# A change to a kernel

A Trainium2 kernel in raw Bass. Each change is traced through the code before it is run; then its result is given, and at the end why.

## The inputs

From the reference program:

~~~python
D_MODEL = 1024
BATCH = 1
SEQ = 256
DEPTH = 1
MEM_LEN = 256
MOBA_HEADS = 8
MOBA_HEAD_DIM = 64
MOBA_BLOCK = 256
MOBA_TOPK = 3
FOX_HEADS = 8
FOX_HEAD_DIM = 64
MEM_HEADS = 4
MEM_HEAD_DIM = 128
Q_BLOCK = 128
ROPE_THETA = 500000.0
ROPE_FRACTION_DIV = 4
N_BRANCHES = 3
D_FF = ((-((-8 * D_MODEL) // 3)) + 255) // 256 * 256
NORM_EPS = 1e-6
MOBA_WIDTH = MOBA_HEADS * MOBA_HEAD_DIM
FOX_WIDTH = FOX_HEADS * FOX_HEAD_DIM
MEM_WIDTH = MEM_HEADS * MEM_HEAD_DIM
IN_SIZES = (MOBA_WIDTH,) * 3 + (FOX_WIDTH,) * 3 + (FOX_HEADS, MEM_WIDTH) + (D_MODEL,) * N_BRANCHES
D_IN = sum(IN_SIZES)
DEPTH_2 = 2
N_MIXERS = 4
N_HEADS = 8
HEAD_DIM = D_MODEL // N_HEADS
ROPE_THETA_2 = 10000.0
HG_CHUNK = 64
DA_HALF = HEAD_DIM // 2
NSA_GROUPS = 2
NSA_HPG = N_HEADS // NSA_GROUPS
CMP_BLOCK = 32
CMP_STRIDE = 16
SLC_BLOCK = 64
SLC_TOPK = 16
WINDOW = 512
NSA_Q_BLOCK = 64
D_FF_2 = 2816
N_EXPERTS = 8
TOP_K = 2
D_FF_EXPERT = 3584
MOE_BLOCK = 128
LN_EPS = 1e-5
NEG = -1e30
FORCE = 1e9
def setup_inputs(seed=0):
    out = dict(first_inputs(seed))
    for name, value in second_inputs(seed + 1).items():
        if name != "x":
            out[name + "_2"] = value
    return out
def setup_inputs(seed=0):
    import zlib
    import numpy as np
    out = dict(_drawn_inputs(seed))
    spreads = {}
    factors = {'g_q_moba': 3.436,
     'g_k_moba': 3.294,
     'g_q_fox': 2.888,
     'g_k_fox': 3.195,
     'g_q_mem': 7.426,
     'g_k_mem': 5.38,
     'g_mem': 3.672,
     'hg_lb_2': 8.0,
     'hg_norm_g_2': 8.0,
     'da_norm_g_2': 8.0}
    for name, (base, spread) in spreads.items():
        noise = np.random.default_rng([zlib.crc32(name.encode()), seed]).standard_normal(out[name].shape)
        drawn = base * np.exp(spread * noise) if base else spread * noise
        out[name] = jnp.asarray(drawn.astype(out[name].dtype))
    for name, factor in factors.items():
        out[name] = (out[name] * factor).astype(out[name].dtype)
    return out
~~~

## The kernel

This version passes the check below. Parts that the changes do not touch are left out, as marked.

~~~python
import math
from contextlib import ExitStack
import numpy as np
import concourse.bass as bass
from concourse import mybir
F32 = mybir.dt.float32
FR = mybir.dt.float32r
U16 = mybir.dt.uint16
BF16 = mybir.dt.bfloat16
ALU = mybir.AluOpType
ACT = mybir.ActivationFunctionType
AX = mybir.AxisListType
D = 1024
S = 256
# ... lines 15 to 31 left out
C_ID = 0
C_TRIU = 128
C_CAUS = 256
# ... lines 35 to 40 left out
C_KEEP = C_LEV
C_END = 2112
V_MIX, V_MEM, V_FFN, V_LNG, V_LNB, V_QF, V_KF, V_QC, V_KC, V_LB = 0, 8, 16, 24, 56, 88, 89, 90, 91, 92
# ... lines 44 to 50 left out
        same = (r[:, None] // (2 * b)) == (r[None, :] // (2 * b))
# ... lines 52 to 71 left out
        self.e, self.own, self.n, self.seen = e, own, 0, {}
    def wait_ge(self, s, v):
        if v > 0 and self.seen.get(s.name, 0) < v:
            self.seen[s.name] = v
            self.e.wait_ge(s, v)
# ... lines 77 to 80 left out
class Banks:
# ... lines 82 to 84 left out
        self.full, self.out, self.last = {}, {}, [None] * 8
    def put(self, name, b, full=None, out=None):
        if full is None:
            self.n_full[b] += 1
            full = (self.s_full[b], self.n_full[b])
        if out is None:
            self.n_out[b] += 1
            out = (self.s_out[b], self.n_out[b])
        self.full[name], self.out[name], self.last[b] = full, out, out
        return full[0]
def build(nc, I, table, out):
    ctx = ExitStack()
    with ctx:
        def sb(name, shape, dt=F32):
            return ctx.enter_context(nc.sbuf_tensor(name, shape, dt))
        ring = sb("ring", [128, NSLOT, 4096])
        H = sb("H", [128, 2, D])
        XH = sb("XH", [128, 8, S], FR)
        XL = sb("XL", [128, 8, S], FR)
        HH, HL = (x[:, :, :].rearrange("p a n -> p (a n)").rearrange("p (t d) -> p t d", t=2) for x in (XH, XL))
        CT = sb("CT", [128, C_KEEP])
        with ExitStack() as part:
            LEVM = part.enter_context(nc.sbuf_tensor("LEVM", [128, 1024], U16))
        PO = sb("PO", [128, 2, CAP], FR)
        POT = sb("POT", [128, 2, 128], FR)
# ... lines 110 to 116 stand in the diff
        LAMB = sb("LAMB", [128, 256])
        BFG = sb("BFG", [128, 8])
        WFG = sb("WFG", [128, 8, 8])
        WRT = sb("WRT", [128, 8, 8])
        W8 = [sb(f"W8{i}", [128, 8, 8], FR) for i in range(4)]
        CNT = sb("CNT", [1, 1], mybir.dt.int32)
        EID = sb("EID", [1, 8], mybir.dt.int32)
        MH = sb("MH", [128, 8])
        SM = sb("SM", [128, 1008])
        WHB = [sb(f"WHB{i}", [128, 2048], FR) for i in range(2)]
        WLB = [sb(f"WLB{i}", [128, 2048], FR) for i in range(2)]
        with ExitStack() as part:
            AR1 = part.enter_context(nc.sbuf_tensor("AR1", [128, 18 * 1024], F32))
            YH = part.enter_context(nc.sbuf_tensor("YH", [128, 4, S], FR))
            YL = part.enter_context(nc.sbuf_tensor("YL", [128, 4, S], FR))
        with ExitStack() as part:
            AR2 = part.enter_context(nc.sbuf_tensor("AR2", [128, 19 * 1024], F32))
        with ExitStack() as part:
            AR3 = part.enter_context(nc.sbuf_tensor("AR3", [128, 16128], F32))
        with ExitStack() as part:
            def pt(name, shape, dt=F32):
                return part.enter_context(nc.sbuf_tensor(name, shape, dt))
# ... lines 139 to 154 left out
        P8 = ctx.enter_context(nc.psum_tensor("PS", [128, 4096], F32))
        PS = [P8[:, 512 * b:512 * b + 512] for b in range(8)]
        def sem(name):
            return ctx.enter_context(nc.semaphore(name))
        s_ring = [sem(f"s_ring{i}") for i in range(NSLOT + 1)]
        s_full = [sem(f"s_full{i}") for i in range(8)]
        s_out = [sem(f"s_out{i}") for i in range(8)]
        s_hi, s_lo, s_used = sem("s_hi"), sem("s_lo"), sem("s_used")
        s_colh, s_cols = sem("s_colh"), sem("s_cols")
        s_ms, s_rs, s_z, s_za = sem("s_ms"), sem("s_rs"), sem("s_z"), sem("s_za")
        s_ssq, s_ss1, s_sq = sem("s_ssq"), sem("s_ss1"), sem("s_sq")
        s_gn, s_rope = sem("s_gn"), sem("s_rope")
        s_tanh, s_mgp, s_mg = sem("s_tanh"), sem("s_mgp"), sem("s_mg")
# ... lines 168 to 174 stand in the diff
        s_ed, s_ee, s_qs, s_ks, s_lv, s_stt, s_vv = (sem(n) for n in ("s_ed", "s_ee", "s_qs", "s_ks", "s_lv", "s_stt", "s_vv"))
        s_gth, s_gg, s_ggp, s_osq, s_od = (sem(n) for n in ("s_gth", "s_gg", "s_ggp", "s_osq", "s_od"))
        s_lam, s_lme, s_rx, s_ru, s_mix, s_dsq, s_doo = (sem(n) for n in ("s_lam", "s_lme", "s_rx", "s_ru", "s_mix", "s_dsq", "s_doo"))
        s_hh, s_hl, s_rt, s_rte, s_mk, s_one, s_most, s_pos, s_gw = (sem(n) for n in ("s_hh", "s_hl", "s_rt", "s_rte", "s_mk", "s_one", "s_most", "s_pos", "s_gw"))
        s_po, s_eh, s_el, s_pot, s_zh, s_zl, s_add, s_h8 = (sem(n) for n in ("s_po", "s_eh", "s_el", "s_pot", "s_zh", "s_zl", "s_add", "s_h8"))
        s_pe, s_act, s_dve, s_pool = sem("s_pe"), sem("s_act"), sem("s_dve"), sem("s_pool")
        o_p2, o_mm, o_mv, o_act, o_dve = sem("o_p2"), sem("o_mm"), sem("o_mv"), sem("o_act"), sem("o_dve")
        o_w = [sem(f"o_w{i}") for i in range(3)]
        banks = Banks(s_full, s_out)
        T = {}
        ident = CT[:, C_ID:C_ID + 128]
        triu = CT[:, C_TRIU:C_TRIU + 128]
        sm_at = [0]
        def sm(n):
            sm_at[0] += n
            assert sm_at[0] <= 1008
            return SM[:, sm_at[0] - n:sm_at[0]]
        def ar(area, at, a, n):
            return area[:, at:at + a * n].rearrange("p (a n) -> p a n", a=a)
        def cols(name, c0, c1):
# ... lines 195 to 235 left out
        FIRST = {}
# ... lines 237 to 265 left out
        MEMR = ar(AR1, 0, 2, D)
        TMPB = ar(AR1, 2048, 2, D)
        TMPA = ar(AR1, 6144, 2, D)
        LEVS = AR1[:, 4096:5120]
        GATE = [ar(AR1, 2048, 2, D), ar(AR1, 0, 2, D), ar(AR1, 0, 2, D)]
        MRG = ar(AR1, 4096, 2, D)
        QT = {n: ar(AR1, 6144 + 1024 * i, 4, S) for i, n in enumerate(("qm", "km", "qf", "kf", "qc", "kc"))}
        VR = {n: ar(AR1, 12288 + 1024 * i, 2, 512) for i, n in enumerate(("vm", "vf", "vc"))}
        XN = ar(AR1, 15360, 2, 512)
        SQ = ar(AR1, 16384, 2, 512)
# ... lines 276 to 284 stand in the diff
            RV[name], RR[name] = sm(2), sm(2)
            for tt in range(2):
                RV[name, tt], RR[name, tt] = RV[name][:, tt:tt + 1], RR[name][:, tt:tt + 1]
        ITEMS = ["kc", "vc", "qc", "qm", "km", "vm", "g20", "g21", "b2", "qf", "kf", "vf", "g00", "g01", "b0", "g10", "g11", "b1", "o0", "o1"]
        AT = {n: i for i, n in enumerate(ITEMS)}
        Q_KINDS = ["kc", "qc", "qm", "km", "qf", "kf"]
        HEADS = {"kc": 4, "qc": 4, "qm": 8, "km": 8, "qf": 8, "kf": 8}
        GAIN_COL = {"kc": V_KC, "qc": V_QC, "qf": V_QF, "kf": V_KF}
        GAIN_ROW = {"qm": 0, "km": 1}
        UNIT = {(n, tt): 2 * i + tt for i, n in enumerate(Q_KINDS) for tt in range(2)}
        SSU, SS8 = {}, {}
        for i, n in enumerate(Q_KINDS):
            for tt in range(2):
                nh = HEADS[n]
                if i < 2:
                    SS8[i, tt] = sm(8), sm(8), sm(8)
# ... lines 301 to 306 left out
        for s, at in enumerate([("km", 0), ("km", 2), ("vm", 0), ("vm", 2), ("g20", 0), ("g20", 2)]):
# ... lines 308 to 310 left out
        for s, at in enumerate([("g00", 0), ("g00", 2), ("g01", 0), ("g01", 2), ("b0", 0), ("b0", 2), ("g10", 0), ("g10", 1), ("g10", 2), ("g10", 3)]):
# ... lines 312 to 314 left out
        QK = {"c": ("qc", "kc"), "m": ("qm", "km"), "f": ("qf", "kf")}
# ... lines 316 to 318 left out
        for a in KINDS:
            base = sm(2 * NH[a])
            for h in range(NH[a]):
                RSUM[a, h] = base[:, 2 * h:2 * h + 2]
# ... lines 323 to 329 stand in the diff
        def head_width(a):
            if a == "c":
# ... lines 332 to 341 left out
        def pe_program(e):
# ... lines 343 to 347 left out
            def next_piece(name, key):
# ... lines 349 to 353 left out
                _, hi, lo = piece(k)
# ... lines 355 to 359 left out
            def turn4(b, src, name, **kw):
                for j in range(3):
                    e.transpose(PS[b][:, 128 * j:128 * j + 128], src[:, 128 * j:128 * j + 128], ident)
                e.transpose(PS[b][:, 384:512], src[:, 384:512], ident).then_inc(banks.put(name, b, **kw), 1)
            def columns(name, src, bs, ready, ln=False, tts=(0, 1), free=None, halves=(0, 1)):
                for tt in tts:
                    T["xfree", name, tt] = free or (s_used, at[0])
                    for half in halves:
# ... lines 368 to 374 left out
                        t.then_inc(banks.put(("cols", name, j), b, out=None if ln else (s_cols, col_at(name, tt, half))), 1)
            def need_columns(name, kt, tt=1):
                pe.wait_ge(s_cols, col_at(name, tt, kt // 4))
            def project(item, name, key, x, bs, after=lambda q: None):
                for q in range(4):
                    hi, lo, used = next_piece(name, key)
                    for tt, b in enumerate(bs):
# ... lines 382 to 392 left out
                        elif q == 3:
                            t.then_inc(banks.put(("p", item, 0), b), 1)
# ... lines 395 to 417 left out
            def project_halves(items, name, x, bss, middle, between):
                k0 = at[0]
                at[0] += 8
                for half in range(2):
                    if half:
                        middle()
                    for a in range(2):
                        for b_ in range(2):
# ... lines 426 to 429 left out
                            for q in (2 * half, 2 * half + 1):
# ... lines 431 to 434 left out
                                _, hi, lo = piece(k)
# ... lines 436 to 441 left out
                            if half and tt == 0:
                                t.then_inc(banks.put(("p", items[c], 0), b), 1)
                            elif half:
                                t.then_inc(s_used, 4)
# ... lines 446 to 448 left out
            def narrow(b, name, x, wh, wl, stage):
                room(b)
                for kt in range(8):
                    need_columns(x, kt)
                    t = mm3(PS[b][0:8, 0:256], wh[:, kt, :], wl[:, kt, :], XH[:, kt, :], XL[:, kt, :], kt == 0, kt == 7)
                t.then_inc(banks.put((name, 0), b), 1)
                room(b)
                e.transpose(PS[b][:, 256:264], stage[:, 0:128], ident[0:8, 0:8])
                e.transpose(PS[b][:, 264:272], stage[:, 128:256], ident[0:8, 0:8]).then_inc(banks.put((name, 1), b), 1)
# ... lines 458 to 464 left out
            def head_step(a, s):
                nh, blocks = NH[a], head_width(a)[2]
                if 1 <= s <= nh:
                    h = s - 1
                    room(3)
                    pe.wait_ge(*banks.out["sc", a, h])
# ... lines 471 to 473 left out
                    t.then_inc(banks.put(("pt", a, h), 3), 1)
                if 2 <= s <= nh + 1:
# ... lines 476 to 487 left out
                    if h == nh - 1:
                        for q in range(2):
                            banks.put(("av", a, q), 4 + q, full=(s_pv, HEAD0[a] + nh))
# ... lines 491 to 514 stand in the diff
                    b = 2 + half
                    room(b)
                    for q in range(2):
# ... lines 518 to 520 left out
                            j = 2 * half + c
                            t = e.transpose(PS[b][:, 256 * c + 128 * tt:256 * c + 128 * tt + 128], YR[:, tt, 128 * j:128 * j + 128], ident)
                    t.then_inc(banks.put(("yt", a, half), b), 1)
# ... lines 524 to 541 stand in the diff
                    if q == 1 and m in Q_KINDS:
                        unit_turn(m, 0)
                    if q == 3 and m in Q_KINDS:
# ... lines 545 to 574 left out
            pe.wait_ge(s_tab, 16)
            e.transpose(PS[0][:, 0:128], VS[:, 0:128], ident).then_inc(banks.put("vt", 0), 1)
# ... lines 577 to 731 left out
            def level(i):
# ... lines 733 to 741 left out
                for n, (s_t, t_t) in enumerate([(0, 1)] if b2 == 128 else [(0, 0), (1, 1)]):
                    for g in range(2):
# ... lines 744 to 748 left out
                        t.then_inc(banks.put(("lv", i, n, g), b), 1)
# ... lines 750 to 763 left out
            for tt in range(2):
                for g in range(2):
# ... lines 766 to 783 left out
                    t.then_inc(banks.put(("ho", tt, g), b), 1)
            columns("ho", OR, (4, 5, 6, 7), lambda tt, half: pe.wait_ge(s_od, 2 * tt + half + 1))
            project_rows(("ho0", "ho1"), "hg_w_out_2", (0, 512), "ho", ((0, 1), (6, 7)), then_columns("ln0", (2, 3, 0, 1), True, "ho1"))
            feed_forward(1, ("ffn_w_gate_2", "ffn_w_up_2", "ffn_w_down_2"), "ln0",
                         second=lambda: columns("ln0", LZ, (2, 3, 0, 1), normed("ln0"), ln=True, tts=(1,), free=(s_used, FIRST["F2"])))
# ... lines 789 to 794 left out
            def da_score(h):
                for tt in range(2):
                    pe.wait_ge(*banks.out["t", f"dq{h // 4}", tt])
# ... lines 798 to 808 stand in the diff
                room(b)
                pe.wait_ge(s_mix, h + 1)
                for j in range(3):
                    t = e.transpose(PS[b][:, 128 * j:128 * j + 128], DP[h % 3][0][:, 128 * j:128 * j + 128], ident)
                t.then_inc(banks.put(("dpt", h), b), 1)
# ... lines 814 to 849 left out
            def heads_columns(half):
                columns("do", OD, (2, 2, 3, 3), lambda tt, h: pe.wait_ge(s_doo, 2 * h + tt + 1), free=(s_used, FIRST["M"] - 8), halves=(half,))
# ... lines 852 to 863 left out
            e.matmul(PS[4][:, 16:24], ONES_M, MK[:, 1, :], start=False, stop=True).then_inc(banks.put("cnt", 4), 1)
# ... lines 865 to 1041 left out
        def act_program(e):
            a = Stream(e, s_act)
            at = [0]
            def split_to(k):
                while at[0] <= min(k, NP - 1):
# ... lines 1047 to 1049 left out
                    src, hi, _ = piece(n)
                    a.wait_ge(s_ring[SLOT[i]], 16 * (USE[i] + 1))
                    a.wait_ge(s_used, AFTER[n] + 1)
                    if n in FRESH:
                        a.wait_ge(*banks.full[FRESH[n]])
                    e.activation(hi, src, ACT.Copy).then_inc(s_hi, 1)
# ... lines 1056 to 1059 left out
            def column_halves(name, scale=None, tts=(0, 1), halves=(0, 1)):
                for tt in tts:
                    a.wait_ge(*T["xfree", name, tt])
                    for half in halves:
                        j = 2 * tt + half
                        a.wait_ge(*banks.full["cols", name, j])
                        ps = PS[banks_of[name][j]].rearrange("p (a n) -> p a n", a=4)
                        x = XH[:, 4 * half:4 * half + 4, 128 * tt:128 * tt + 128]
                        if scale is None:
                            e.activation(x, ps, ACT.Copy).then_inc(s_colh, 1)
# ... lines 1070 to 1075 left out
            def norm_halves(name, k, tt):
# ... lines 1077 to 1079 left out
                a.wait_ge(*banks.full["cols", name, j])
                for c in range(4):
                    t = e.activation(LT[:, j, 128 * c:128 * c + 128], PS[banks_of[name][j]][:, 128 * c:128 * c + 128], ACT.Identity, bias=VT[:, b_ + c:b_ + c + 1], scale=VT[:, g + c:g + c + 1])
                t.then_inc(banks.out["cols", name, j][0], 1)
                for half in range(2):
                    j = 2 * tt + half
                    a.wait_ge(*banks.out["cols", name, j])
                    e.activation(XH[:, 4 * half:4 * half + 4, 128 * tt:128 * tt + 128], LT[:, j, :].rearrange("p (a n) -> p a n", a=4), ACT.Copy).then_inc(s_colh, 1)
            def squares(n):
                nh = HEADS[n]
                for tt in range(2):
# ... lines 1091 to 1096 left out
                    e.activation(SQ[:, tt, :], PS[PAIR[n][tt]][:, :], ACT.Square).then_inc(s_sq, 1)
            def copies(n):
                for tt in range(2):
                    a.wait_ge(*banks.full["p", n, tt])
                    e.activation(VR[n][:, tt, :], PS[PAIR[n][tt]][:, :], ACT.Copy).then_inc(banks.out["p", n, tt][0], 1)
            def gates(n):
                i, c = int(n[1]), int(n[2])
                for tt in range(2):
# ... lines 1105 to 1110 left out
                        for t2 in range(2):
                            for c2 in range(2):
                                a.wait_ge(*banks.out["br", "c", t2, c2])
# ... lines 1114 to 1120 stand in the diff
                else:
                    e.activation(dst, src, ACT.Copy).then_inc(banks.out["t", n, tt][0], 1)
            def head_step(k, s):
                nh = NH[k]
                k0, width, _ = head_width(k)
                if 1 <= s <= nh:
# ... lines 1127 to 1129 left out
                    e.activation(PTBUF[k][h % 2][:, 0:width], PS[3][:, 0:width], ACT.Copy).then_inc(banks.out["pt", k, h][0], 1)
                if s < nh:
# ... lines 1132 to 1138 left out
                    elif k == "f":
                        a.wait_ge(*banks.full["t", "kf", 1])
                    scale = 128.0 ** -0.5 if k == "c" else 0.125
                    nm, rs = NM[k, h], RSUM[k, h]
                    e.activation(p[:, 0:k0], PS[2][:, 0:k0], ACT.Exp, bias=nm[:, 0:1], scale=scale, accum_out=rs[:, 0:1])
                    e.activation(p[:, k0:width], PS[2][:, k0:width], ACT.Exp, bias=nm[:, 1:2], scale=scale, accum_out=rs[:, 1:2]).then_inc(banks.out["sc", k, h][0], 1)
            def y_halves(k):
                if k != "c":
                    a.wait_ge(*T["y read", KINDS[KINDS.index(k) - 1]])
                for half in range(2):
                    a.wait_ge(*banks.full["yt", k, half])
                    e.activation(YH[:, 2 * half:2 * half + 2, :], PS[2 + half][:, :].rearrange("p (a n) -> p a n", a=2), ACT.Copy).then_inc(s_yh, 1)
            def forget(stage):
                if stage == 0:
                    a.wait_ge(*banks.out["fg", 1])
# ... lines 1154 to 1157 left out
                    e.activation(FA3, FA2, ACT.Ln, bias=1.0).then_inc(s_lga, 1)
# ... lines 1159 to 1181 left out
            a.wait_ge(s_pset, 1)
            e.activation(WARM, MH[:, :], ACT.Exp)
            e.dma_start(CT[:, :], table[:, 0:C_KEEP]).then_inc(s_tab, 16)
            a.wait_ge(s_pset, 2)
# ... lines 1186 to 1289 left out
            def level_copy(i):
                for n in range(1 if i == 0 else 2):
                    for g in range(2):
# ... lines 1293 to 1295 left out
                        src = PS[b][:, :].rearrange("p (j n) -> p j n", j=4)
                        if i == 0:
                            e.activation(STT[:, 2, 4 * g:4 * g + 4, :], src, ACT.Copy).then_inc(banks.out["lv", i, n, g][0], 1)
                        else:
                            e.activation(STT[0:64, n, 4 * g:4 * g + 4, 64:128], src[0:64, :, 64:128], ACT.Copy).then_inc(banks.out["lv", i, n, g][0], 1)
            def rows_copy(n, bs):
                c = int(n[2])
                for tt in range(2):
                    a.wait_ge(*banks.full["p", n, tt])
                    if n[1] == "g":
                        e.activation(GN[:, tt, 512 * c:512 * c + 512], PS[bs[tt]][:, :], ACT.Tanh, scale=0.5).then_inc(banks.out["p", n, tt][0], 1)
                    else:
                        e.activation(VV[:, tt, 512 * c:512 * c + 512], PS[bs[tt]][:, :], ACT.Copy).then_inc(banks.out["p", n, tt][0], 1)
# ... lines 1309 to 1341 left out
            def norm_rows(name):
                k = int(name[2])
                a.wait_ge(s_nb, 2 * k + 2)
                e.activation(LZ[:, 1, :], H[:, 1, :], ACT.Identity, bias=LNB[k][:, 1:2], scale=RR[name][:, 1:2]).then_inc(s_za, 1)
# ... lines 1346 to 1361 left out
            def da_rows(n, i):
                c = int(n[2])
                for tt in range(2):
# ... lines 1365 to 1373 stand in the diff
                    a.wait_ge(s_pv, 20 + h - 6 + 1)
                e.activation(DPT[h % 6][:, 0:384], PS[2 + h % 2][:, 0:384], ACT.Copy).then_inc(banks.out["dpt", h][0], 1)
            def da_exps(h):
                for c in range(2):
# ... lines 1378 to 1381 left out
                    e.activation(p[:, 0:128], PS[4 + c][:, 0:128], ACT.Exp, bias=nm[:, 0:1], scale=0.125, accum_out=rs[:, 0:1])
                    e.activation(p[:, 128:384], PS[4 + c][:, 128:384], ACT.Exp, bias=nm[:, 1:2], scale=0.125, accum_out=rs[:, 1:2]).then_inc(banks.out["dsc", h, c][0], 1)
# ... lines 1384 to 1414 left out
            for tt in range(2):
                a.wait_ge(*banks.full["rt", 0])
                a.wait_ge(*((s_hd, HD_ROWS[2]) if tt else (s_hp, HP_AT[2, 0])))
                e.activation(HH[:, tt, :], H[:, tt, :], ACT.Copy).then_inc(s_hh, 1)
# ... lines 1419 to 1424 left out
            def gathered(ex, q):
# ... lines 1426 to 1429 left out
                e.activation(EH[:, 4 * q:4 * q + 4, :], PS[b].rearrange("p (j n) -> p j n", j=4), ACT.Copy).then_inc(banks.out["ga", ex, q, n][0], 1)
# ... lines 1431 to 1549 left out
        def dve_program(e):
            v = Stream(e, s_dve)
            at = [0]
            def split_to(k):
                while at[0] <= min(k, NP - 1):
                    n = at[0]
                    at[0] += 1
                    src, hi, lo = piece(n)
# ... lines 1558 to 1564 left out
            def mean_square(name, x, scale, eps, after=None):
                if after is not None:
                    v.wait_ge(*after)
                e.tensor_scalar(RV[name], x, scale, eps, ALU.mult, ALU.add).then_inc(s_ms, 1)
# ... lines 1569 to 1571 left out
            def column_lows(name, scale=None, tts=(0, 1), halves=(0, 1)):
                for tt in tts:
                    for half in halves:
# ... lines 1575 to 1579 left out
                        if scale is None:
                            e.tensor_tensor(l2, ps, h2.bitcast(F32), ALU.subtract).then_inc(s_cols, 1)
# ... lines 1582 to 1586 left out
            def norm_lows(name, k, tt):
# ... lines 1588 to 1590 left out
                v.wait_ge(*banks.full["cols", name, j])
# ... lines 1592 to 1594 left out
                t.then_inc(banks.out["cols", name, j][0], 1)
                for half in range(2):
# ... lines 1597 to 1599 left out
                    e.tensor_tensor(XL[xs], LT[:, j, :].rearrange("p (a n) -> p a n", a=4), XH[xs].bitcast(F32), ALU.subtract).then_inc(s_cols, 1)
            def unit_squares(n):
                nh = HEADS[n]
                for tt in range(2):
                    v.wait_ge(s_sq, UNIT[n, tt] + 1)
                    t = v.step(e.tensor_reduce(SSU[n, tt][:, 0:nh], SQ[:, tt, :].rearrange("p (h d) -> p h d", h=nh), AX.X, ALU.add))
                    mean_square((n, tt), SSU[n, tt], nh / 512, 1e-6, t)
            def unit_rows(n):
                nh = HEADS[n]
                for tt in range(2):
# ... lines 1610 to 1612 left out
                    r = root((n, tt))[:, 0:nh].unsqueeze(2).to_broadcast([128, nh, 512 // nh])
                    x = XN[:, tt, :].rearrange("p (h d) -> p h d", h=nh)
                    e.tensor_tensor(x, PS[PAIR[n][tt]][:, :].rearrange("p (h d) -> p h d", h=nh), r, ALU.mult).then_inc(banks.out["p", n, tt][0], 1)
                    if n in GAIN_ROW:
                        v.wait_ge(s_bc, 16 * 8)
                        v.wait_ge(*banks.out["p", n, tt])
                        e.tensor_tensor(x, x, GM[:, GAIN_ROW[n], :].unsqueeze(1).to_broadcast([128, 8, 64]), ALU.mult).then_inc(s_gn, 1)
# ... lines 1620 to 1626 left out
            def head_step(k, s):
                nh = NH[k]
# ... lines 1629 to 1637 stand in the diff
                    v.wait_ge(*v.step(e.tensor_reduce(mx[:, 1:2], PS[2][:, k0:width], AX.X, ALU.max)))
                    if k == "f":
                        w = W2[k, h]
                        v.wait_ge(*v.step(e.scalar_tensor_tensor(out=w, in0=mx, scalar=0.125, in1=CUMR[:, :, h], op0=ALU.mult, op1=ALU.add)))
                        e.tensor_tensor(nm, CUMR[:, :, h], w, ALU.subtract).then_inc(s_nm, 1)
                    else:
                        e.tensor_scalar(nm, mx, -(128.0 ** -0.5) if k == "c" else -0.125, None, ALU.mult).then_inc(s_nm, 1)
                if s == nh + 1:
# ... lines 1646 to 1650 left out
                    for q in range(2):
                        rb = RINV[k].rearrange("p (h q) -> p h q", q=2)[:, :, q:q + 1].to_broadcast([128, nh, 512 // nh])
                        e.tensor_tensor(YR[:, q, :].rearrange("p (h d) -> p h d", h=nh), PS[4 + q][:, :].rearrange("p (h d) -> p h d", h=nh), rb, ALU.mult).then_inc(banks.out["av", k, q][0], 1)
            def y_lows(k):
                for half in range(2):
                    v.wait_ge(s_yh, 2 * KINDS.index(k) + half + 1)
                    h2 = YH[:, 2 * half:2 * half + 2, :]
                    e.tensor_tensor(YL[:, 2 * half:2 * half + 2, :], PS[2 + half][:, :].rearrange("p (a n) -> p a n", a=2), h2.bitcast(F32), ALU.subtract).then_inc(banks.out["yt", k, half][0], 1)
# ... lines 1659 to 1665 stand in the diff
                    v.wait_ge(*banks.out["fg", 1])
# ... lines 1667 to 1676 stand in the diff
                for tt in range(2):
                    for c in range(2):
                        b = (0, 1, 6, 7)[2 * tt + c]
# ... lines 1680 to 1718 left out
            mean_square("mem", SS_MEM, 1.0 / D, 1e-6)
            split_to(0)
            for tt in range(2):
# ... lines 1722 to 1729 stand in the diff
            split_to(2)
            v.wait_ge(s_ssq, 4)
            mean_square("x", SS_X, 1.0 / D, 1e-6)
# ... lines 1733 to 1737 left out
            for i, w in enumerate((WFG, WRT)):
                t = v.step(e.tensor_copy(W8[2 * i][:, :, :], w[:, :, :]))
                v.wait_ge(*t)
                e.tensor_tensor(W8[2 * i + 1][:, :, :], w[:, :, :], W8[2 * i][:, :, :].bitcast(F32), ALU.subtract).then_inc(s_w8, 1)
# ... lines 1742 to 1774 left out
            def feed_forward(f):
                n_c = -(-FF // 512)
                def turned(c):
                    m = min(512, FF - 512 * c)
                    for tt in range(2):
                        th, tl = (HTH[:, tt, 0:m], HTL[:, tt, 0:m]) if c < n_c - 1 else (ZH[:, 256 * tt:256 * tt + 256], ZL[:, 256 * tt:256 * tt + 256])
                        v.wait_ge(s_hth, 2 * (n_c * f + c) + tt + 1)
                        e.tensor_tensor(tl, PS[6 + tt][:, 0:m], th.bitcast(F32), ALU.subtract).then_inc(s_htl, 1)
# ... lines 1783 to 2304 left out
        def pool_program(e):
# ... lines 2306 to 2309 left out
            def rope(n):
                for tt in range(2):
# ... lines 2312 to 2318 left out
                    p.wait_ge(s_tab, 16)
# ... lines 2320 to 2334 left out
            def spread(ap, n):
                return ap.rearrange("(a b) -> a b", a=1).to_broadcast([128, n])
            e.memset(MH[:, :], -0.5).then_inc(s_pset, 1)
            e.memset(VS[:, 0:128], 0.0).then_inc(s_pset, 1)
            for dst, name, n in ((GM[:, 0, :], "g_q_moba", 64), (GM[:, 1, :], "g_k_moba", 64), (NG[:, 0, :], "hg_norm_g_2", 128),
                                 (NG[:, 1, :], "da_norm_g_2", 128), (LAMB[:, :], "da_lam_2", 256), (BFG[:, :], "b_forget", 8)):
                e.dma_start(dst, spread(I[name], n)).then_inc(s_bc, 16)
            e.dma_start(WFG[:, :, :], I["w_in"].rearrange("(t p) n -> p t n", p=128)[:, :, 3072:3080]).then_inc(s_bc, 16)
            e.dma_start(WRT[:, :, :], I["moe_w_router_2"].rearrange("(t p) n -> p t n", p=128)).then_inc(s_bc, 16)
            p.wait_ge(s_pset, 1)
# ... lines 2345 to 2362 stand in the diff
                    p.wait_ge(*banks.out["br", "m", tt, c])
                    p.wait_ge(*banks.out["br", "c", tt, c])
# ... lines 2365 to 2384 left out
            def gain_gates(n):
                c = int(n[2])
                p.wait_ge(s_bc, 16 * 8)
                for tt in range(2):
                    g4 = GN[:, tt, 512 * c:512 * c + 512].rearrange("p (h d) -> p h d", h=4)
                    p.wait_ge(s_gg, 2 * c + tt + 1)
                    e.tensor_tensor(g4, g4, NG[:, 0, :].unsqueeze(1).to_broadcast([128, 4, 128]), ALU.mult).then_inc(s_ggp, 1)
# ... lines 2392 to 2415 left out
            norm_vectors(2)
            def rope_add(n):
# ... lines 2418 to 2423 stand in the diff
            inverse_root(("da", 1))
            inverse_root(("ln2", 0))
# ... lines 2426 to 2437 left out
        def sp_program(e):
# ... lines 2439 to 2453 left out
            def load(i):
# ... lines 2455 to 2457 left out
                elif SLOT[i] == NSLOT:
                    q.wait_ge(s_used, FIRST["E"])
                    e.dma_start(CT2[:, :], table[:, C_LAST:C_END]).then_inc(s_tab2, 16)
                src = source(i)
                e.dma_start(slot(i)[:, 0:t * n].rearrange("p (t n) -> p t n", t=src.shape[1]), src).then_inc(s_ring[SLOT[i]], 16)
# ... lines 2463 to 2475 left out
        def sp_second(e):
            q = Stream(e, s_pe)
            q.wait_ge(s_add, 4 * NE)
            for ex in range(NE):
                for c in range(7):
                    k = 7 * ex + c
                    for i, (name, n0, n1) in enumerate((("moe_w_gate_2", 512 * c, 0), ("moe_w_up_2", 512 * c, 0), ("moe_w_down_2", 4 * c, 4))):
                        src = I[f"{name}.{ex}"].rearrange("(t p) n -> p t n", p=128)
                        src = src[:, n0:n0 + n1, :] if n1 else src[:, :, n0:n0 + 512]
# ... lines 2485 to 2487 left out
                        e.dma_start(OV[i], src).then_inc(o_w[i], 16)
# ... lines 2489 to 2491 left out
        SG, KK, LF, CC, QQ, QS, KS = (ar(AR2, 2048 * i, 8, S) for i in range(7))
        EE, DD, RM = SG, LF, QS
        STT = AR2[:, 14336:17408].rearrange("p (a h n) -> p a h n", a=3, h=8)
        VV = ar(AR2, 17408, 2, D)
        GN = BC
        OR = ar(AR2, 4096, 2, D)
        SQ2 = ar(AR2, 0, 2, D)
        LEVELS = (128, 64, 32, 16, 8, 4, 2, 1, 0)
        LEVEL_AT = {(n, q): i for i, (n, q) in enumerate((n, q) for n in ("hg0", "hg1", "hv0", "hv1") for q in (1, 3))}
# ... lines 2501 to 2507 stand in the diff
        DP = [DP6[2 * i:2 * i + 2] for i in range(3)]
        DPT = [AR3[:, 14080 + 384 * i:14464 + 384 * i] for i in range(5)] + [AR3[:, 3072:3456]]
# ... lines 2510 to 2521 left out
        for part_name, told in (("F1", ("cols", "mg", 3)), ("F2", ("cols", "ho", 3)), ("M", ("dpt", 7))):
            for j in range(-4, 0):
                FRESH[FIRST[part_name] + j] = told
# ... lines 2525 to 2562 left out
        def _(e):
            pe_program(e)
        @block.scalar
        def _(e):
            act_program(e)
        @block.vector
        def _(e):
            dve_program(e)
        @block.gpsimd
        def _(e):
            pool_program(e)
        @block.sync
        def _(e):
# ... lines 2576 to 2586 left out
    arrays, I = {}, {}
# ... lines 2588 to 2597 left out
        I[name] = ap
# ... lines 2599 to 2608 left out
~~~

## The check

Each version is built for the chip and then run in the instruction-level simulator with its race detector on. The run must end, and the outputs must be finite and agree with the reference within bounds. A version can fail by a data race, a semaphore race, a deadlock, NaN or inf, wrong values, a read of memory that it has not written, or a refusal by the build. The simulator fills memory that was never written with NaN and refuses most reads of bytes that still belong to an earlier tile.

## Change 1, to the kernel above

~~~diff
--- before.py
+++ after.py
@@ -110,7 +110,7 @@
         VS = sb("VS", [128, 256])
         VT = sb("VT", [128, 128])
         IDB = sb("IDB", [128, 128], BF16)
-        CSB = sb("CSB", [128, 256], BF16)
+        CSB = sb("CSB", [128, 128], BF16)
         BC = sb("BC", [128, 2, D])
         NG = sb("NG", [128, 2, 128])
         GM = sb("GM", [128, 2, 64])
@@ -168,7 +168,7 @@
         s_nm, s_pv, s_yh = sem("s_nm"), sem("s_pv"), sem("s_yh")
         s_const, s_w8, s_sel, s_lga, s_lg, s_levm = (sem(n) for n in ("s_const", "s_w8", "s_sel", "s_lga", "s_lg", "s_levm"))
         s_tab, s_x, s_mem, s_vec, s_bc, s_ln, s_outd, s_lvt, s_pset = (sem(n) for n in ("s_tab", "s_x", "s_mem", "s_vec", "s_bc", "s_ln", "s_outd", "s_lvt", "s_pset"))
-        s_tab2 = sem("s_tab2")
+        s_tab2, s_kz, s_kd = sem("s_tab2"), sem("s_kz"), sem("s_kd")
         s_hid, s_hth, s_htl, s_sgt, s_ub, s_perm = sem("s_hid"), sem("s_hth"), sem("s_htl"), sem("s_sgt"), sem("s_ub"), sem("s_perm")
         s_nb, s_hp, s_hd = sem("s_nb"), sem("s_hp"), sem("s_hd")
         s_lbd, s_lbe, s_sg, s_kk, s_lf, s_cc, s_q0, s_set = (sem(n) for n in ("s_lbd", "s_lbe", "s_sg", "s_kk", "s_lf", "s_cc", "s_q0", "s_set"))
@@ -276,9 +276,11 @@
         PTB = ar(AR1, 17408, 2, 512)
         PM, PMT = ar(AR1, 2048, 2, 512), ar(AR1, 3072, 2, 512)
         ONE = AR1[:, 17408:17536]
-        SEL = ar(AR1, 16384, 8, 128)[0:8]
+        LGP = AR1[:, 17536:17792].rearrange("p (a n) -> p a n", a=2)
         YR = BC[:, :, 0:512]
-        NCT = VS[0:8, 0:256]
+        NCT = VS[:, 0:256]
+        KH = {"km": (ar(AR1, 7168, 4, S), ar(AR1, 9216, 4, S)), "kf": (ar(AR1, 8192, 4, S), ar(AR1, 9216, 4, S)),
+              "qf": (ar(AR1, 10240, 4, S), ar(AR1, 11264, 4, S))}
         SS_MEM, SS_X, SS_1 = sm(2), sm(2), sm(4)
         RV, RR = {}, {}
         for name in ("mem", "x", "f1"):
@@ -323,7 +325,7 @@
                 MX[a, h], NM[a, h], W2[a, h] = (sm(2), sm(2), sm(2)) if a == "c" else (MX["c", h % 4], NM["c", h % 4], W2["c", h % 4])
             RSUM[a] = base
         RINV = {a: sm(2 * NH[a]) for a in KINDS}
-        FZ, FA1, FA2, FA3, LG = (sm(16).rearrange("p (a h) -> p a h", a=2) for _ in range(5))
+        FZ, FA1, FA2, FA3 = (sm(16).rearrange("p (a h) -> p a h", a=2) for _ in range(4))
         CUMR = sm(16).rearrange("p (a h) -> p a h", a=2)
         PBUF = {"c": [PM[:, 0, :], PM[:, 1, :]], "m": [PM[:, 0, :], PM[:, 1, :]], "f": [XN[:, 0, :], XN[:, 1, :]]}
         PTBUF = {"c": [PMT[:, 0, :], PMT[:, 1, :]], "m": [PMT[:, 0, :], PMT[:, 1, :]], "f": [PTB[:, 0, :], PTB[:, 1, :]]}
@@ -491,24 +493,23 @@
                 if s < nh:
                     h = s
                     qn, kn = QK[a]
-                    q_, k_ = QT[qn], QT[kn]
                     room(2)
                     for tt in range(2):
                         pe.wait_ge(*banks.out["t", qn, tt])
                         pe.wait_ge(*banks.out["t", kn, tt])
                     if a == "c":
                         for qt in range(2):
-                            t = e.matmul(PS[2][:, 256 * qt:256 * qt + 256], q_[:, h, 128 * qt:128 * qt + 128], k_[:, h, :], start=True, stop=True)
+                            t = e.matmul(PS[2][:, 256 * qt:256 * qt + 256], QT[qn][:, h, 128 * qt:128 * qt + 128], QT[kn][:, h, :], start=True, stop=True)
                     else:
-                        o, j = 64 * (h % 2), h // 2
-                        pe.wait_ge(s_const, 3)
+                        j = h // 2
+                        q_, k_ = QT[qn] if a == "m" else KH[qn][h % 2], KH[kn][h % 2]
+                        pe.wait_ge(s_const, 2)
+                        pe.wait_ge(s_kz, 2)
+                        if a == "f":
+                            pe.wait_ge(s_sel, 4)
                         for a0, a1, qt, n in ((0, 128, 0, 128), (128, 384, 1, 256)):
-                            e.matmul(PS[2][:, a0:a1], q_[o:o + 64, j, 128 * qt:128 * qt + 128], k_[o:o + 64, j, 0:n], start=True, stop=False)
-                            if a == "f":
-                                pe.wait_ge(s_sel, 1)
-                                pe.wait_ge(*banks.out["cum"])
-                                e.matmul(PS[2][:, a0:a1], SEL[:, h, :], NCT[:, 0:n], start=False, stop=False)
-                            t = e.matmul(PS[2][:, a0:a1], IDB[:, :], CSB[:, 256 - n:256], start=False, stop=True)
+                            e.matmul(PS[2][:, a0:a1], q_[:, j, 128 * qt:128 * qt + 128], k_[:, j, 0:n], start=True, stop=False)
+                            t = e.matmul(PS[2][:, a1 - 128:a1], IDB[:, :], CSB[:, :], start=False, stop=True)
                     t.then_inc(banks.put(("sc", a, h), 2), 1)
             def y_turn(a):
                 for half in range(2):
@@ -524,18 +525,18 @@
             def forget(stage):
                 if stage == 0:
                     pe.wait_ge(s_w8, 1)
-                    narrow(3, "fg", "x", W8[0], W8[1], NCT)
+                    narrow(3, "fg", "x", W8[0], W8[1], NCT[0:8])
                 else:
                     room(3)
                     pe.wait_ge(s_lg, 1)
                     pe.wait_ge(s_pset, 3)
                     pe.wait_ge(s_tab, 16)
-                    e.matmul(PS[3][0:8, 0:128], LG[:, 0, :], triu, start=True, stop=True)
-                    e.matmul(PS[3][0:8, 128:256], LG[:, 0, :], ONE, start=True, stop=False)
-                    e.matmul(PS[3][0:8, 128:256], LG[:, 1, :], triu, start=False, stop=True)
-                    e.matmul(PS[3][:, 256:264], triu, LG[:, 0, :], start=True, stop=True)
-                    e.matmul(PS[3][:, 264:272], ONE, LG[:, 0, :], start=True, stop=False)
-                    e.matmul(PS[3][:, 264:272], triu, LG[:, 1, :], start=False, stop=True).then_inc(banks.put("cum", 3), 1)
+                    e.matmul(PS[3][:, 0:128], LGP[:, 0, :], triu, start=True, stop=True)
+                    e.matmul(PS[3][:, 128:256], LGP[:, 0, :], ONE, start=True, stop=False)
+                    e.matmul(PS[3][:, 128:256], LGP[:, 1, :], triu, start=False, stop=True)
+                    e.matmul(PS[3][:, 256:264], triu, LGP[:, 0, 0:8], start=True, stop=True)
+                    e.matmul(PS[3][:, 264:272], ONE, LGP[:, 0, 0:8], start=True, stop=False)
+                    e.matmul(PS[3][:, 264:272], triu, LGP[:, 1, 0:8], start=False, stop=True).then_inc(banks.put("cum", 3), 1)
             def after_first(n):
                 def f(q):
                     m = ITEMS[AT[n] - 1] if AT[n] else ""
@@ -798,11 +799,11 @@
                     pe.wait_ge(*banks.out["t", f"dk{h // 4}", tt])
                 for c in range(2):
                     b = 4 + c
-                    o = 64 * c
                     room(b)
+                    pe.wait_ge(s_kd, 2)
                     for a0, a1, qt, n in ((0, 128, 0, 128), (128, 384, 1, 256)):
-                        e.matmul(PS[b][:, a0:a1], QD[o:o + 64, h, 128 * qt:128 * qt + 128], KD[o:o + 64, h, 0:n], start=True, stop=False)
-                        t = e.matmul(PS[b][:, a0:a1], IDB[:, :], CSB[:, 256 - n:256], start=False, stop=True)
+                        e.matmul(PS[b][:, a0:a1], QD[:, h, 128 * qt:128 * qt + 128], KD[c][:, h % 4, 0:n], start=True, stop=False)
+                        t = e.matmul(PS[b][:, a1 - 128:a1], IDB[:, :], CSB[:, :], start=False, stop=True)
                     t.then_inc(banks.put(("dsc", h, c), b), 1)
             def da_turn(h):
                 b = 2 + h % 2
@@ -1114,7 +1115,23 @@
                     e.activation(GATE[i][:, tt, 512 * c:512 * c + 512], PS[PAIR[n][tt]][:, :], ACT.Tanh, scale=0.5).then_inc(banks.out["p", n, tt][0], 1)
             def unit_columns(n, tt):
                 a.wait_ge(*banks.full["t", n, tt])
-                dst, src = QT[n][:, :, 128 * tt:128 * tt + 128], PS[3][:, :].rearrange("p (j n) -> p j n", j=4)
+                src = PS[3][:, :].rearrange("p (j n) -> p j n", j=4)
+                if n in KH:
+                    if n != "km":
+                        a.wait_ge(*banks.full["sc", "c", 3])
+                    if n == "kf":
+                        a.wait_ge(*banks.full["sc", "m", 7])
+                    for x in range(2):
+                        o = slice(64 * x, 64 * x + 64)
+                        to = KH[n][x][o, :, 128 * tt:128 * tt + 128]
+                        if n in GAIN_COL:
+                            c = GAIN_COL[n]
+                            t = e.activation(to, src[o], ACT.Copy, scale=VT[o, c:c + 1])
+                        else:
+                            t = e.activation(to, src[o], ACT.Copy)
+                    t.then_inc(banks.out["t", n, tt][0], 1)
+                    return
+                dst = QT[n][:, :, 128 * tt:128 * tt + 128]
                 if n in GAIN_COL:
                     c = GAIN_COL[n]
                     e.activation(dst, src, ACT.Copy, scale=VT[:, c:c + 1]).then_inc(banks.out["t", n, tt][0], 1)
@@ -1365,9 +1382,18 @@
                     a.wait_ge(*banks.full["p", n, tt])
                     e.activation(VD[:, tt, 512 * c:512 * c + 512], PS[((0, 1), (6, 7))[i % 2][tt]][:, :], ACT.Copy).then_inc(banks.out["p", n, tt][0], 1)
             def rope_columns(n, tt):
-                dst = (QD if n[1] == "q" else KD)[:, 4 * int(n[2]):4 * int(n[2]) + 4, 128 * tt:128 * tt + 128]
+                i, cs = int(n[2]), slice(128 * tt, 128 * tt + 128)
+                src = PS[2 + tt][:, :].rearrange("p (j n) -> p j n", j=4)
                 a.wait_ge(*banks.full["t", n, tt])
-                e.activation(dst, PS[2 + tt][:, :].rearrange("p (j n) -> p j n", j=4), ACT.Copy).then_inc(banks.out["t", n, tt][0], 1)
+                if n[1] == "q":
+                    e.activation(QD[:, 4 * i:4 * i + 4, cs], src, ACT.Copy).then_inc(banks.out["t", n, tt][0], 1)
+                else:
+                    if i:
+                        a.wait_ge(*banks.full["dsc", 3, 1])
+                    for c in range(2):
+                        o = slice(64 * c, 64 * c + 64)
+                        t = e.activation(KD[c][o, :, cs], src[o], ACT.Copy)
+                    t.then_inc(banks.out["t", n, tt][0], 1)
             def da_copy(h):
                 a.wait_ge(*banks.full["dpt", h])
                 if h >= 6:
@@ -1629,9 +1655,6 @@
                 k0, width, _ = head_width(k)
                 if s < nh:
                     h = s
-                    if k == "f" and h == 0:
-                        v.wait_ge(s_sq, 12)
-                        e.tensor_copy(SEL, CT[0:8, C_ID:C_ID + 8].unsqueeze(2).to_broadcast([8, 8, 128])).then_inc(s_sel, 1)
                     mx, nm = MX[k, h], NM[k, h]
                     v.wait_ge(*banks.full["sc", k, h])
                     v.step(e.tensor_reduce(mx[:, 0:1], PS[2][:, 0:k0], AX.X, ALU.max))
@@ -1659,7 +1682,7 @@
             def forget(stage):
                 if stage == 0:
                     v.wait_ge(*banks.full["fg", 0])
-                    e.tensor_copy(NCT, PS[3][0:8, 0:256]).then_inc(banks.out["fg", 0][0], 1)
+                    e.tensor_copy(NCT[0:8], PS[3][0:8, 0:256]).then_inc(banks.out["fg", 0][0], 1)
                     v.wait_ge(*banks.full["fg", 1])
                     v.wait_ge(s_bc, 16 * 8)
                     e.tensor_tensor(FZ, PS[3][:, 256:272].rearrange("p (a h) -> p a h", a=2), BFG[:, :].unsqueeze(1).to_broadcast([128, 2, 8]), ALU.add).then_inc(banks.out["fg", 1][0], 1)
@@ -1667,10 +1690,12 @@
                     t = v.step(e.tensor_scalar(FA1, FZ, 0.0, None, ALU.min))
                     v.wait_ge(s_lga, 1)
                     v.wait_ge(*t)
-                    e.tensor_tensor(LG, FA1, FA3, ALU.subtract).then_inc(s_lg, 1)
+                    v.wait_ge(s_pset, 4)
+                    e.tensor_tensor(LGP[:, :, 0:8], FA1, FA3, ALU.subtract)
+                    e.tensor_tensor(LGP[:, :, 64:72], FA1, FA3, ALU.subtract).then_inc(s_lg, 1)
                 else:
                     v.wait_ge(*banks.full["cum"])
-                    e.tensor_scalar(NCT, PS[3][0:8, 0:256], -8.0, None, ALU.mult)
+                    e.tensor_scalar(NCT, PS[3][:, 0:256], -8.0, None, ALU.mult)
                     e.tensor_copy(CUMR, PS[3][:, 256:272].rearrange("p (a h) -> p a h", a=2)).then_inc(banks.out["cum"][0], 1)
             def branch(k):
                 i = BR[k]
@@ -1722,8 +1747,7 @@
                 e.tensor_scalar(TMPB[:, tt, :], MEMR[:, tt, :], root("mem")[:, tt:tt + 1], None, ALU.mult).then_inc(s_z, 1)
             v.wait_ge(s_tab, 16)
             e.tensor_copy(IDB[:, :], ident).then_inc(s_const, 1)
-            e.memset(CSB[:, 0:128], 0.0).then_inc(s_const, 1)
-            e.tensor_copy(CSB[:, 128:256], CT[:, C_CAUS:C_CAUS + 128]).then_inc(s_const, 1)
+            e.tensor_copy(CSB[:, :], CT[:, C_CAUS:C_CAUS + 128]).then_inc(s_const, 1)
             split_to(1)
             v.wait_ge(*banks.out["vt"])
             column_lows("mem", V_MEM)
@@ -2345,18 +2369,36 @@
             inverse_root("mem")
             inverse_root("x")
             e.memset(ONE, 1.0).then_inc(s_pset, 1)
+            e.memset(LGP, 0.0).then_inc(s_pset, 1)
             for n in ("kc", "qc"):
                 for tt in range(2):
                     inverse_root((n, tt))
+            p.wait_ge(*banks.full["cols", "x", 3])
+            for x in range(2):
+                e.memset(KH["km"][x][64 - 64 * x:128 - 64 * x], 0.0).then_inc(s_kz, 1)
             p.wait_ge(s_lvt, 16)
             e.tensor_copy(LEVM[:, :], LEVS).then_inc(s_levm, 1)
             for n in ("qm", "km"):
                 for tt in range(2):
                     inverse_root((n, tt))
                 rope(n)
+            def cumulated(x):
+                o = slice(64 - 64 * x, 128 - 64 * x)
+                e.tensor_copy(KH["kf"][x][o], NCT[o].unsqueeze(1).to_broadcast([64, 4, S])).then_inc(s_sel, 1)
+            p.wait_ge(s_tab, 16)
+            p.wait_ge(*banks.full["sc", "c", 3])
+            for x in range(2):
+                o = slice(64 - 64 * x, 128 - 64 * x)
+                c = C_ID + 64 * (1 - x)
+                ones = CT[o, c:c + 8].rearrange("p (j x) -> p j x", x=2)[:, :, x:x + 1].to_broadcast([64, 4, S])
+                e.tensor_copy(KH["qf"][x][o], ones).then_inc(s_sel, 1)
+            p.wait_ge(*banks.out["cum"])
+            cumulated(0)
             for n in ("qf", "kf"):
                 for tt in range(2):
                     inverse_root((n, tt))
+            p.wait_ge(*banks.full["sc", "m", 7])
+            cumulated(1)
             for tt in range(2):
                 for c in range(2):
                     m, g = MRG[:, tt, 512 * c:512 * c + 512], GATE[0][:, tt, 512 * c:512 * c + 512]
@@ -2418,6 +2460,9 @@
                 for tt in range(2):
                     p.wait_ge(*banks.out["p", n, tt])
                     e.tensor_tensor(RX[:, tt, :], RX[:, tt, :], RU[:, tt, :], ALU.add).then_inc(s_ru, 1)
+            p.wait_ge(s_used, FIRST["E"])
+            for c in range(2):
+                e.memset(KD[c][64 - 64 * c:128 - 64 * c], 0.0).then_inc(s_kd, 1)
             for n in ROPED:
                 rope_add(n)
             inverse_root(("da", 0))
@@ -2501,7 +2546,8 @@
         LEVELS_LATE = [8]
         VD = ar(AR3, 0, 2, D)
         TQ = ar(AR3, 2048, 2, 512)
-        QD, KD = ar(AR3, 3840, 8, S), ar(AR3, 5888, 8, S)
+        QD = ar(AR3, 3840, 8, S)
+        KD = [ar(AR3, 5888 + 1024 * c, 4, S) for c in range(2)]
         RX, RU = ar(AR3, 7936, 2, 512), ar(AR3, 8960, 2, 512)
         OD = ar(AR3, 12032, 2, D)
         DP6 = [AR3[:, 9984 + 384 * i:10368 + 384 * i] for i in range(5)] + [AR3[:, 3456:3840]]
~~~

### Trace

1. Hunks in order.
- `CSB` shrinks to [128,128] bf16; new semaphores `s_kz`, `s_kd`.
- AR1: `SEL` goes; `LGP` = 17536:17792; `NCT` becomes all 128 partitions of `VS`; `KH` km = (7168, 9216), kf = (8192, 9216), qf = (10240, 11264), 1024 columns each. `LG` leaves SM.
- PE `head_step`: K=128 score matmuls into PS[2]; mask matmul on `a1-128:a1`; waits `s_const` 2, `s_kz` 2, `s_sel` 4.
- PE `forget`: `LGP` operands, PS[3] outputs on 128 partitions.
- PE `da_score`: `KD[c][:, h % 4]`, wait `s_kd` 2.
- ACT `unit_columns`, `rope_columns`: half-partition copies into `KH`, `KD[c]`.
- DVE: `SEL` copy removed; two `LGP` writes after `s_pset` 4; `NCT` full write; `CSB` memset removed.
- Pool: memsets of `LGP`, `KH["km"]`, `KD`; copies into `KH["qf"]`, `KH["kf"]`.
- AR3: `KD` = two buffers at 5888 and 6912.

2. Aliases. QT sits at qm 6144, km 7168, qf 8192, kf 9216, qc 10240, kc 11264. So KH km0 = old km, km1 = kf1 = old kf, kf0 = old qf, qf0 = qc, qf1 = kc. `TMPA` covers 6144:8192 and thus km0. `ONE` and `LGP` lie inside `PTB[:, 0, :]` (17408:17920).

3. Counts. `s_const`: IDB gives 1, CSB gives 2; both precede any m score and the wait is 2. `s_pset`: MH 1, VS 2, ONE 3, LGP 4, all on Pool; earlier waits on 1, 2, 3 keep their meaning because the new increment comes fourth. `s_kz` and `s_kd` each reach 2, the full total. `s_sel`: two `ones` copies, `cumulated(0)`, `cumulated(1)` make 4, the total. No partial count is waited for on the new semaphores.

4. Arithmetic for f. `LGP` holds the log gates in columns 0:8 and 64:72 with zeros elsewhere, so `NCT` rows 0:8 and 64:72 hold −8·cumsum and the other rows zero. Head h=2j+x: for x=0, o=64:128, c=C_ID+64; `CT[64+r, 64+m]` is δ(r,m); the view picks m=2j. qf0 row 64+r of block j is δ(r,2j), kf0 row 64+r is NCT head r. The product adds head 2j. For x=1, o=0:64, c=C_ID, m=2j+1, NCT rows 0:8. h=0 gives j=0, x=0, head 0; h=5 gives j=2, m=5; h=7 gives j=3, m=7. The data halves come from ACT with o=64x, the opposite half. This matches the old `SEL`·`NCT` term.

5. m and da scores. Full `QT["qm"]` against km[x] with the other half zero selects head 2j+x. `KD[c]` likewise selects half c; `rope_columns` writes block j of group i, read as `h % 4`. Correct provided the zeros exist.

6. Accumulation bits. Trip 1: start=True on 0:128, mask adds on 0:128. Trip 2: start=True on 128:384 clears the bank's bits, sets 128:384, mask adds on 256:384. The Trainium skill, PSUM — Partial Sum Buffer, states that a first matmul clears bits but not data, so 0:128 survives. The two groups are not open together. The first matmul of trip 2 has stop=False, and the mask matmul, which has stop=True, does not write columns 128:256; the same page says the last flag has no effect on hardware. In `forget` all groups are sequential and `LGP` is fully initialised by the memset, so PS[3][:, 0:256] is written on 128 partitions before DVE reads it.

7. `LGP` writers. Pool memset, then DVE after `s_pset` 4; the two DVE writes are disjoint and the increment rides the second; the PSUM page states the VectorE queue is strict FIFO. PE waits `s_lg` 1. Does the memset hit live data at 17536? `ONE` next to it is set at the same point; earlier printed areas end at TMPA 8192, and XN, SQ end at 17408. Later `PTB[:,0]` is overwritten by ACT after pt f0, which PE issues after the cum matmuls that read `LGP`; ACT waits on that pt bank (lines left out). Closed on PE order.

8. `KH["km"]` memset against `TMPA`. `p.wait_ge(*banks.full["cols","x",3])` follows the last x transpose; the writer of the source precedes it through PE's ready wait. Whether `TMPA` serves as a scratch output for squares is in omitted lines; `s_ssq` 4 feeds `mean_square("x")`, which precedes `inverse_root("x")` on Pool. ACT's km writes touch the opposite partitions and follow PE's later `t km` bank.

9. qf0/qf1 over qc/kc. Pool and ACT (`n != "km"`) both wait `full["sc","c",3]`, the last c score. The TensorE page states matmuls end in program order, so earlier c reads are done. ACT's earlier writes of qc, kc precede through `out["t",...]`. Ordered.

10. kf1 over km1. ACT kf and `cumulated(1)` both wait `full["sc","m",7]`, the last reader. The Pool memset of km1 rows 0:64 precedes PE's `s_kz` wait and thus that signal. kf0 (8192) has no other printed user.

11. Deadlock question. `sc m 7`: m steps are scheduled in omitted lines 308–310; c steps are at km, vm, g20; f steps start at g00; m has 10 steps, so they fall between g21 and vf. The kf turn happens at q==1 and q==3 of vf. If ACT reached `unit_columns("kf",0)` before its exp of m head 6, PE's `room(2)` for sc m7 would block. With two steps per item from g21: g21 s0–1, b2 or qf onward; ten steps must end before g00, so s7 comes at least two slots before the end. If slots run at q=0,2 through vf, s8 and s9 fall in vf and s7 at (kf,2), before the kf turn. The list is left out. Pool: `out["cum"]` is awaited before `inverse_root(("qf", tt))`; a cycle needs cum to depend on the qf rows; the forget placement is left out. `sc m 7` on Pool comes after the kf roots, so it blocks none of the roots up to kf.

12. `NCT` reuse. DVE's full write to `VS` follows `full["cum"]`, after PE's vt and fg transposes that read `VS`. Pool reads after `out["cum"]`, carried by the later DVE instruction. No printed later writer of `VS`.

13. Removed block. `v.wait_ge(s_sq, 12)` guarded only `SEL` over `SQ`; `pe.wait_ge(*banks.out["cum"])` is replaced by the chain through `s_sel` 4. `CUMR` is same-engine on DVE with `full["sc","f",h]` now downstream of `out["cum"]`.

14. `KD`. Memset after `s_used` ≥ `FIRST["E"]`; AR3 5888:7936 shares bytes with AR2 (LF, OR at 4096:6144, CC) and the feed-forward tiles. The same wait guards the printed `CT2` load into reused space; which tiles part E's predecessor keeps there is left out. Group 1 overwrites after `full["dsc",3,1]`, the last reader of group 0. A cycle arises if ACT's `rope_columns("dk1")` precedes `da_exps(2)`; that order is left out. Of `dk0` and `dk1`, heads 0–3 wait only on `dk0`.

15. Legality. Pool operands are all SBUF, starting at partition 0 or 64, same partitions in and out. ACT reads PSUM at 64:128 with scale on the same partitions. The fp32 matmuls start at partition 0. bf16 mask operands match.

16. Weighing. No fault is certain from the printed lines. Riskiest: the `KD` memset into space shared with earlier phases, closed by `p.wait_ge(s_used, FIRST["E"])`, then the new ACT waits on `sc m 7` and `dsc 3,1`, whose freedom from cycles depends on omitted schedules. A pass is forecast, with a race or deadlock as the residual risk.

Verdict before the run: it passes the check (chance of passing: 62 in 100).

### Result

The version failed with a data race.

~~~text
RaceCondition: Serialization hazard (Pool instruction with Q7 core 4 writing SBUF partitions 64-79 then Pool instruction with Q7 core 0 writing SBUF partitions 64-79): the earlier instruction is Pool instruction #23 and engine Pool is only synchronized with Pool instructions through #21 when the current instruction issues; two Q7 cores both reading, or both writing, the same 16 SBUF partitions at the same time can corrupt data and hang the Pool engine (seen on trn2 hardware). Make the Pool engine wait for the earlier instruction's completion before it issues the current one.
Earlier instruction:
I-18048 :  PL TensorTensor wait:S[s_ms]>=6 out=[dt.float32@SM_set+108:[[1008, 128], [1, 4]]] in=[dt.float32@SM_set+100:[[1008, 128], [1, 4]], dt.float32@MH_set:[[8, 128], [1, 4]]] op=AluOpType.pow  update:S[s_rs]++1
Current instruction:
I-18050 :  PL Memset wait:S[s_full3]>=4 out=[dt.float32@AR1_set+1186816:[[18432, 64], [1, 1024]]] mode=Const constant=0  update:S[s_kz]++1
~~~

## Trying a fix

The earlier line, Pool #23, is the root ending at `s_ms` 6: `("qc", 1)`, after mem, x, two kc and the other qc. It starts at partition 0, so core 4 writes 64-79. The current line, the first `KH["km"]` memset, starts at 64, so core 0 writes 64-79. Waiting for `full["cols", "x", 3]` proves Pool completion only through #21. The change added this start-64 work; `LEVM`'s copy is the opposite crossing, the `KH["qf"]` fills repeat both, and the `KH["kf"]` and `KD` fills repeat the opposite one. Each crossing needs a completion wait. Doing the 0:64 half first keeps the usual cores, and its completion covers all earlier Pool compute instructions. The start-64 half can then follow, with a wait before start-0 work resumes. This needs no count from left-out lines.

~~~diff
--- before.py
+++ after.py
@@ -2375,6 +2375,7 @@
                     inverse_root((n, tt))
             p.wait_ge(*banks.full["cols", "x", 3])
-            for x in range(2):
+            for x in (1, 0):
                 e.memset(KH["km"][x][64 - 64 * x:128 - 64 * x], 0.0).then_inc(s_kz, 1)
+                p.wait_ge(s_kz, 2 - x)
             p.wait_ge(s_lvt, 16)
             e.tensor_copy(LEVM[:, :], LEVS).then_inc(s_levm, 1)
@@ -2388,11 +2389,13 @@
             p.wait_ge(s_tab, 16)
             p.wait_ge(*banks.full["sc", "c", 3])
-            for x in range(2):
+            for x in (1, 0):
                 o = slice(64 - 64 * x, 128 - 64 * x)
                 c = C_ID + 64 * (1 - x)
                 ones = CT[o, c:c + 8].rearrange("p (j x) -> p j x", x=2)[:, :, x:x + 1].to_broadcast([64, 4, S])
                 e.tensor_copy(KH["qf"][x][o], ones).then_inc(s_sel, 1)
+                p.wait_ge(s_sel, 2 - x)
             p.wait_ge(*banks.out["cum"])
             cumulated(0)
+            p.wait_ge(s_sel, 3)
             for n in ("qf", "kf"):
                 for tt in range(2):
@@ -2462,6 +2465,7 @@
                     e.tensor_tensor(RX[:, tt, :], RX[:, tt, :], RU[:, tt, :], ALU.add).then_inc(s_ru, 1)
             p.wait_ge(s_used, FIRST["E"])
-            for c in range(2):
+            for c in (1, 0):
                 e.memset(KD[c][64 - 64 * c:128 - 64 * c], 0.0).then_inc(s_kd, 1)
+                p.wait_ge(s_kd, 2 - c)
             for n in ROPED:
                 rope_add(n)
~~~

Every start-64 group now has a completed start-0 instruction before it and a completion wait after it. The waits count Pool's own earlier increments, so they add no cycle, and the totals stay 2 for `s_kz`, 4 for `s_sel` and 2 for `s_kd`. No space is added. The remaining risk is a fault hidden so far: reuse of `KD` or `KH` bytes, or a cycle through `cum`, `("sc", "m", 7)` or `("dsc", 3, 1)` in left-out schedules. A pass is more likely than not. Chance of passing: 72 in 100.

The patched version passed the check.

The pass bears out the waits on `s_kz`, `s_sel` and `s_kd` together; no hunk was tested alone, and the version was not run on a chip. The patch cures the fault and keeps the half-partition fills. It orders slightly more than the fault needs: `p.wait_ge(s_sel, 2 - x)` at x=0 also holds `cumulated(0)`, which uses the same cores. Naming the root `("qc", 1)` rests on the left-out body of `inverse_root`.

## Why change 1 failed

The deciding rule comes from the message: two Q7 cores must not write, or both read, the same 16 partitions at once, even at different bytes (SM, AR1). The Trainium skill, GPSIMD Engine Reference, agrees that consecutive Pool instructions are no barrier between cores. Before the change the printed Pool compute instructions started at partition 0, so each core kept its own partitions. Whether the cores meet on trn2 depends on timing.

The trace in hindsight. Step 15 closed the place: "Pool operands are all SBUF, starting at partition 0 or 64, same partitions in and out." It tested legality and assumed that a start at 64 needs no ordering. Step 8 checked the memset only for byte overlap with `TMPA` and ACT's writes. No step looked at its Pool neighbour, `inverse_root((n, tt))` directly above, with only a TensorE wait between.

The printed code showed a new kind of access: Pool writes on `64 - 64 * x:128 - 64 * x` beside 128-partition Pool writes. The GPSIMD page's warning on unsynchronised cores would have raised the question.

Step 11 guessed an omitted schedule. The risk ranked first in step 16 was not the fault: `p.wait_ge(s_used, FIRST["E"])` stands unchanged in the patched version.

To carry over. The Q7 cores of a Pool compute instruction are counted from the start partition of the operand. When a change adds one whose operand starts at another partition than those of the Pool instructions before or after it, check whether two different cores both write, or both read, the same 16 partitions while the earlier instruction may be unfinished; that is a race even at different bytes. Look for a wait that proves the earlier instruction complete, or for start partitions that give those partitions to the same core.
